# Forward pass of a network with attention, convolution, FFN and experts

A Trainium2 kernel in Tile, and a series of changes to it. Each change is traced through the code, then its result is given.

The kernel runs normalisation, projections, attention, a 31-tap convolution and feed-forward or expert layers over activations kept on chip. `slab` streams weights by `nc.sync.dma_start` into `raw` tiles; ScalarE rounds each to an F32R `hi` and VectorE writes the remainder `lo`. `mm3` and `mm3w` issue three matmuls per product (hi by hi, hi by lo, lo by hi) into `[128, 512]` fp32 PSUM tiles, four slots for tag `acc` and four for tag `mm`. Norms pass through `rsqrt` (in `conv` directly, otherwise by `rstd_of`), and the sigmoids of `mixer1`, `conv` and `ada_setup` through `sigmoid_`, on ScalarE and VectorE. Semaphores are generated from the recorded reads and writes of each tile, and tiles of one tag take turns in its slots.

## The inputs

The reference program's inputs, by name, type and shape:

~~~text
x: float32 [1, 256, 1024]
positions: int32 [1, 256]
attn_norm_g: float32 [2, 1024]
ffn_norm_g: float32 [2, 1024]
w_in: float32 [2, 1024, 2328]
w_out: float32 [2, 1024, 1024]
q_norm_g: float32 [2, 64]
k_norm_g: float32 [2, 3, 64]
cmp_pos_k: float32 [2, 32, 64]
cmp_w1_k: float32 [2, 2048, 128]
cmp_w2_k: float32 [2, 128, 64]
cmp_pos_v: float32 [2, 32, 64]
cmp_w1_v: float32 [2, 2048, 128]
cmp_w2_v: float32 [2, 128, 64]
conv_w: float32 [2, 31, 512]
conv_b: float32 [2, 512]
conv_ln_g: float32 [2, 512]
conv_ln_b: float32 [2, 512]
ffn_w_gate: float32 [1, 1024, 3584]
ffn_w_up: float32 [1, 1024, 3584]
ffn_w_down: float32 [1, 3584, 1024]
moe_router: float32 [1, 1024, 8]
moe_w_gate: float32 [1, 8, 1024, 3584]
moe_w_up: float32 [1, 8, 1024, 3584]
moe_w_down: float32 [1, 8, 3584, 1024]
c_2: float32 [1, 1024]
ctx_2: float32 [1, 256, 1024]
c_ctx_2: float32 [1024]
w_ada_2: float32 [2, 1024, 6144]
b_ada_2: float32 [2, 6144]
g_mix_2: float32 [2, 1024]
g_ffn_2: float32 [2, 1024]
w_gate_up_2: float32 [2, 1024, 5632]
w_down_2: float32 [2, 2816, 1024]
swa_w_qkv_2: float32 [1, 1024, 1536]
swa_g_q_2: float32 [1, 64]
swa_g_k_2: float32 [1, 64]
swa_sink_2: float32 [1, 16]
swa_w_o_2: float32 [1, 1024, 1024]
na_w_qkv_2: float32 [1, 1024, 3072]
na_g_q_2: float32 [1, 64]
na_g_k_2: float32 [1, 64]
na_rpb_2: float32 [1, 16, 15, 31]
na_w_o_2: float32 [1, 1024, 1024]
pool_w_2: float32 [0, 4, 256, 256]
pool_b_2: float32 [0, 4, 256]
pool_scale_2: float32 [0, 1024]
mla_w_a_2: float32 [0, 1024, 416]
mla_g_cq_2: float32 [0, 256]
mla_g_ckv_2: float32 [0, 128]
mla_w_uq_2: float32 [0, 256, 1536]
mla_w_ukv_2: float32 [0, 128, 2048]
mla_g_q_2: float32 [0, 96]
mla_g_k_2: float32 [0, 96]
mla_w_o_2: float32 [0, 1024, 1024]
~~~

## The kernel

This version passes the check below. Parts that the changes do not touch are left out, as marked.

~~~python
from contextlib import ExitStack
import math
import numpy as np
import concourse.bass as bass
import concourse.tile as tile
from concourse import mybir
F32 = mybir.dt.float32
F32R = mybir.dt.float32r
BF16 = mybir.dt.bfloat16
I32 = mybir.dt.int32
AF = mybir.ActivationFunctionType
OP = mybir.AluOpType
AX = mybir.AxisListType
PSUM = bass.MemoryType.PSUM
D = 1024
S = 256
HD = 64
EPS = 1e-6
NEG = -1e30
DFF = 3584
DFF2 = 2816
NE = 8
CONST_COLS = {}
# ... lines 24 to 26 left out
    def add(name, a):
        nonlocal pos
        a = np.asarray(a, np.float32).reshape(128, -1)
        CONST_COLS[name] = (pos, pos + a.shape[1])
        pos += a.shape[1]
        parts.append(a)
# ... lines 33 to 67 left out
CONSTS = _const_array()
def bc(ap, shape):
    return ap.to_broadcast(shape)
class Net:
    def __init__(self, tc, ctx, a, out):
# ... lines 73 to 77 left out
        P = lambda name, **kw: ctx.enter_context(tc.tile_pool(name=name, **kw))
# ... lines 79 to 84 left out
    def acc(self, name="acc"):
        return self.ps.tile([128, 512], F32, tag="acc", bufs=4, name=name)
    def mm(self, name="mm", dt=F32):
        return self.ps.tile([128, 512], dt, tag="mm", bufs=4, name=name)
    def slab(self, src, nk, n, name="w"):
        nc = self.nc
        res = []
        for k0 in range(0, nk, 4):
            raw = self.wp.tile([128, 4, 512], F32, tag="raw", bufs=self.nraw, name=name + "_raw")
            kk = min(4, nk - k0)
            nc.sync.dma_start(raw[:, :kk, :n], src[k0 * 128:(k0 + kk) * 128, :].rearrange("(k p) n -> p k n", p=128))
            for i in range(0, kk, 2):
                hi = self.wp.tile([128, 2, 512], F32R, tag="whi", bufs=self.nhi, name=name + "_hi")
                lo = self.wp.tile([128, 2, 512], F32R, tag="wlo", bufs=self.nhi, name=name + "_lo")
                nc.scalar.activation(hi[:, :, :n], raw[:, i:i + 2, :n], AF.Copy)
                nc.vector.tensor_tensor(lo[:, :, :n], raw[:, i:i + 2, :n], hi[:, :, :n].bitcast(F32), op=OP.subtract)
                for k in range(2):
                    res.append((hi[:, k, :n], lo[:, k, :n]))
        return res
    def mm3(self, out, lh, ll, rh, rl, start, stop, **kw):
        mm = self.nc.tensor.matmul
        mm(out, lh, rh, start=start, stop=False, **kw)
        mm(out, lh, rl, start=False, stop=False, **kw)
        mm(out, ll, rh, start=False, stop=stop, **kw)
    def split(self, hi, lo, src):
        self.nc.scalar.activation(hi, src, AF.Copy)
        self.nc.vector.tensor_tensor(lo, src, hi.bitcast(F32), op=OP.subtract)
    def setup(self):
        nc, a, const = self.nc, self.a, self.const
        cw = CONST_COLS["above"][0]
        self.cst = const.tile([128, cw], F32, name="cst")
        nc.sync.dma_start(self.cst[:, :128], a["consts"][:, :128])
        nc.sync.dma_start(self.cst[:, 128:], a["consts"][:, 128:cw])
        tmp = self.wp.tile([128, 384], F32, tag="raw", bufs=self.nraw, name="cst2")
        nc.sync.dma_start(tmp, a["consts"][:, cw:])
        c = {k: self.cst[:, v[0]:v[1]] if v[0] < cw else tmp[:, v[0] - cw:v[1] - cw] for k, v in CONST_COLS.items()}
        self.c = c
        self.ident = c["ident"]
        self.identr = const.tile([128, 128], F32R, name="identr")
        nc.vector.tensor_copy(self.identr, self.ident)
        self.flipr = const.tile([128, 128], F32R, name="flipr")
        nc.vector.tensor_copy(self.flipr, c["flip"])
        self.identb = const.tile([128, 128], BF16, name="identb")
        nc.vector.tensor_copy(self.identb, self.ident)
        self.above = const.tile([128, 128], BF16, name="aboveb")
        nc.vector.tensor_copy(self.above, c["above"])
        self.below = const.tile([128, 128], BF16, name="belowb")
        nc.vector.tensor_copy(self.below, c["below"])
        self.trib = const.tile([128, 128], BF16, name="trib")
        nc.vector.tensor_copy(self.trib, c["tri"])
        self.onesb = const.tile([128, 128], BF16, name="onesb")
        nc.vector.memset(self.onesb, 1.0)
        self.mean512 = const.tile([128, 128], F32, name="mean512")
        nc.vector.memset(self.mean512, 1.0 / 512)
        rows = self.wp.tile([128, 128], F32, tag="raw", bufs=self.nraw, name="rows")
# ... lines 140 to 143 left out
        self.cols = const.tile([128, 128], F32, name="cols")
        def add(key, src, n):
            nonlocal r
            nc.gpsimd.dma_start(rows[r:r + n, :], src)
            self.col[key] = self.cols[:, r:r + n]
            self.col_at[key] = r
            r += n
# ... lines 151 to 166 left out
        cwr = self.wp.tile([62, 512], F32, tag="raw", bufs=self.nraw, name="cwr")
        nc.gpsimd.dma_start(cwr, a["conv_w"].rearrange("l k c -> (l k) c"))
        self.convw = const.tile([128, 4, 62], F32, name="convw")
        for j in range(4):
            pt = self.mm()
            nc.tensor.transpose(pt[:, :62], cwr[:, j * 128:(j + 1) * 128], self.ident[:62, :62])
            nc.vector.tensor_copy(self.convw[:, j, :], pt[:, :62])
        self.rope_tables()
        self.ada_setup()
    def alloc_pT(self, pool):
        self.pT = []
        for i in range(2):
            h = pool.tile([128, 4, 256], F32R, name=f"pTh{i}")
            l = pool.tile([128, 4, 256], F32R, name=f"pTl{i}")
            self.nc.gpsimd.memset(h.bitcast(F32), 0.0)
            self.nc.gpsimd.memset(l.bitcast(F32), 0.0)
            self.pT.append((h, l))
        self.ipt = 0
    def rope_tables(self):
        nc, a, const = self.nc, self.a, self.const
        pi = const.tile([128, 3], I32, name="pos_i")
        nc.vector.memset(pi, 0)
        pos = a["positions"]
        nc.gpsimd.dma_start(pi[:, 0:2], pos.rearrange("o (t p) -> p (o t)", p=128))
        for h in range(2):
            nc.gpsimd.dma_start(pi[15 * h:15 * h + 15, 2:3],
                                bass.AP(tensor=pos.tensor, offset=pos.offset + 31, ap=[[16, 15], [1, 1]]))
        pf = const.tile([128, 3], F32, name="pos_f")
        nc.vector.tensor_copy(pf, pi)
        ang = const.tile([128, 3, 8], F32, name="ang")
        nc.vector.tensor_tensor(ang, bc(pf[:, :, None], [128, 3, 8]), bc(self.c["invf"][:, None, :], [128, 3, 8]),
                                op=OP.mult)
        self.rope1 = const.tile([128, 2, 3, 8], F32, name="rope1")
        two_pi = 2 * math.pi
        c1 = 6.28125
        c2 = float(np.float32(np.round((two_pi - c1) * 2 ** 21) / 2 ** 21))
        c3 = two_pi - c1 - c2
        magic = 1.5 * 2 ** 23
        for i, shift in ((0, 0.25), (1, 0.0)):
            n = const.tile([128, 3, 8], F32, name=f"turn{i}")
            r = const.tile([128, 3, 8], F32, name=f"red{i}")
            nc.vector.tensor_scalar(n, ang, 1 / two_pi, shift, op0=OP.mult, op1=OP.add)
            nc.vector.tensor_scalar(n, n, magic, None, op0=OP.add)
            nc.vector.tensor_scalar(n, n, magic, None, op0=OP.subtract)
            nc.vector.scalar_tensor_tensor(r, n, -c1, ang, op0=OP.mult, op1=OP.add)
            nc.vector.scalar_tensor_tensor(r, n, -c2, r, op0=OP.mult, op1=OP.add)
            nc.vector.scalar_tensor_tensor(r, n, -c3, r, op0=OP.mult, op1=OP.add)
            if i == 0:
                nc.vector.tensor_scalar(r, r, math.pi / 2, None, op0=OP.add)
            lim = 3.14159
            nc.vector.tensor_scalar(r, r, lim, -lim, op0=OP.min, op1=OP.max)
            nc.scalar.activation(self.rope1[:, i], r, AF.Sin)
    def rstd_of(self, ss, shape, n, name="rstd"):
        nc = self.nc
        r = self.small.tile(shape, F32, tag=f"rstd{shape[-1]}", name=name)
        v = self.small.tile(shape, F32, tag=f"var{shape[-1]}", name="var")
        nc.vector.tensor_scalar(v, ss, 1.0 / n, EPS, op0=OP.mult, op1=OP.add)
        self.rsqrt(r, v, self.small.tile(shape, F32, tag=f"rst{shape[-1]}", name="rst"))
        return r
    def rsqrt(self, r, v, t):
        nc = self.nc
        nc.scalar.activation(r, v, AF.Ln)
        nc.scalar.activation(r, r, AF.Exp, scale=-0.5)
        nc.vector.scalar_tensor_tensor(t, r, -0.5, r, op0=OP.mult, op1=OP.mult)
        nc.vector.tensor_tensor(t, t, v, op=OP.mult)
        nc.vector.scalar_tensor_tensor(r, t, 1.5, r, op0=OP.add, op1=OP.mult)
    def row_rstd(self, x, pool):
        nc = self.nc
        sq = pool.tile([128, D], F32, tag="s4", bufs=3, name="sqj")
        ss = self.small.tile([128, 1], F32, name="ss")
        nc.scalar.activation(sq, x, AF.Square, accum_out=ss)
        return self.rstd_of(ss, [128, 1], D)
    def to_T(self, hi, lo, src, t, T=None):
        nc = self.nc
        for h in range(2):
            pt = self.mm("xt")
            for k in range(4):
                nc.tensor.transpose(pt[:, k * 128:(k + 1) * 128], src[:, (4 * h + k) * 128:(4 * h + k + 1) * 128],
                                    self.ident)
            v = pt.rearrange("p (k t) -> p k t", k=4)
            self.split(hi[:, 4 * h:4 * h + 4, t * 128:(t + 1) * 128], lo[:, 4 * h:4 * h + 4, t * 128:(t + 1) * 128], v)
    def brow(self, pool, src, n, tag, bufs=1, eng=None):
        t = pool.tile([128, n], F32, tag=tag, bufs=bufs, name=tag)
        (eng or self.nc.gpsimd).dma_start(t, bass.AP(tensor=src.tensor, offset=src.offset, ap=[[0, 128], [1, n]]))
        return t
    def head_rms(self, pool, v, gains, tag):
        nc = self.nc
        H = v.shape[1]
        sq = pool.tile([128, H, HD], F32, tag="hsq", bufs=1, name="hsq")
        nc.scalar.activation(sq, v, AF.Square)
        ss = self.small.tile([128, H], F32, tag=f"hss{H}", name="hss")
        nc.vector.tensor_reduce(ss, sq, axis=AX.X, op=OP.add)
        r = self.rstd_of(ss, [128, H], HD)
        nc.vector.tensor_tensor(v, v, bc(r[:, :, None], [128, H, HD]), op=OP.mult)
        for h0, h1, g in gains:
            nc.vector.tensor_tensor(v[:, h0:h1], v[:, h0:h1], bc(g[:, None, :], [128, h1 - h0, HD]), op=OP.mult)
    def sigmoid_(self, out, x, tmp):
        nc = self.nc
        nc.scalar.activation(tmp, x, AF.Exp, scale=-1.0)
        nc.vector.tensor_scalar(tmp, tmp, 1.0, None, op0=OP.add)
        nc.vector.reciprocal(out, tmp)
    def mixer1(self, l):
        nc, a, tc = self.nc, self.a, self.tc
        P = 128
        x = self.x
        with ExitStack() as es:
            pool = es.enter_context(tc.tile_pool(name=f"mix{l}", bufs=1))
# ... lines 274 to 277 left out
            xh = pool.tile([P, 8, S], F32R, name="xh")
            xl = pool.tile([P, 8, S], F32R, name="xl")
            for t in range(2):
                r = self.row_rstd(x[:, t], pool)
                xs = pool.tile([P, D], F32, tag="s4", bufs=3, name="xs")
# ... lines 283 to 285 left out
            hp = pool.tile([P, 4, 30 + S], F32, name="hpad")
            nc.gpsimd.memset(hp[:, :, :30], 0.0)
            wa = self.slab(w_in[:, 1304:1816], 8, 512, "wa")
            wg = self.slab(w_in[:, 1816:2328], 8, 512, "wg")
            for j in range(4):
# ... lines 291 to 295 left out
                sg = pool.tile([P, S], F32, tag="sg", bufs=1, name="sg")
                self.sigmoid_(sg, pt[:, 256:512], sg)
                nc.vector.tensor_tensor(hp[:, j, 30:], pt[:, 0:256], sg, op=OP.mult)
            pr = pool.tile([P, 2, 12, HD], F32, name="pr")
            cv = pool.tile([P, 2, 4, HD], F32, name="cv")
            v = pool.tile([P, 2, 2, 2, HD], F32, name="v")
            gt = pool.tile([P, 2, 24], F32, name="gates")
# ... lines 303 to 312 left out
            for t in range(2):
# ... lines 314 to 319 left out
                self.sigmoid_(gt[:, t], pt[:, 256:280], gt[:, t])
# ... lines 321 to 328 left out
            qT = pool.tile([P, 8, S], F32R, name="qT")
            kT = pool.tile([P, 2, 2, 2, S], F32R, name="kT")
            for t in range(2):
                self.head_rms(pool, pr[:, t], [(0, 8, qg), (8, 10, kg[:, 64:128]), (10, 12, kg[:, 128:192])], "h1")
                self.rope16(pool, pr[:, t], self.rope1[:, 0, t], self.rope1[:, 1, t], P)
                hl = pool.tile([P, 8, 2, HD], F32R, tag="s4", bufs=3, name="hl")
# ... lines 335 to 342 left out
                kl = pool.tile([P, 4, 2, 2, HD], F32R, tag="s4", bufs=3, name="kl")
# ... lines 344 to 353 left out
            vz_h = pool.tile([P, 2, 2, 5, HD], F32R, name="vzh")
            vz_l = pool.tile([P, 2, 2, 5, HD], F32R, name="vzl")
# ... lines 356 to 359 left out
            mh = pool.tile([P, 8, S], F32R, tag="xh", name="mixh")
            ml = pool.tile([P, 8, S], F32R, tag="xl", name="mixl")
            pch = pool.tile([P, S], F32R, name="pch")
            pcl = pool.tile([P, S], F32R, name="pcl")
            ptc = self.mm("pct")
            for t in range(2):
# ... lines 366 to 370 left out
                pc = pool.tile([P, 8, 16], F32, tag="pc", bufs=2, name="pc")
# ... lines 372 to 375 left out
                mx = self.small.tile([P, 8], F32, tag="cmx", name="cmx")
                nc.vector.tensor_reduce(mx, pc[:, :, :15], axis=AX.X, op=OP.max)
                nc.vector.tensor_scalar(mx, mx, -1e25, None, op0=OP.max)
                nc.vector.tensor_tensor(pc[:, :, :15], pc[:, :, :15], bc(mx[:, :, None], [P, 8, 15]), op=OP.subtract)
                nc.scalar.activation(pc[:, :, :15], pc[:, :, :15], AF.Exp, scale=0.125)
                sm = self.small.tile([P, 8], F32, tag="csm", name="csm")
                nc.vector.tensor_reduce(sm, pc[:, :, :15], axis=AX.X, op=OP.add)
                nc.vector.tensor_scalar(sm, sm, 1.1754943508222875e-38, None, op0=OP.max)
                nc.vector.reciprocal(sm, sm)
                g3 = gt[:, t].rearrange("p (h b) -> p h b", b=3)
                nc.vector.tensor_tensor(sm, sm, g3[:, :, 0], op=OP.mult)
                nc.vector.tensor_tensor(pc[:, :, :15], pc[:, :, :15], bc(sm[:, :, None], [P, 8, 15]), op=OP.mult)
                nc.tensor.transpose(ptc[:, t * P:(t + 1) * P], pc.rearrange("p h n -> p (h n)"), self.ident)
            self.split(pch, pcl, ptc[:, :S])
            for c in range(4):
# ... lines 391 to 394 left out
                for j in range(2):
                    h = 2 * c + j
                    pth, ptl = self.attn1_head(pool, h, kv, qT, kT, gt)
                    for br in range(2):
                        for kc in range(2):
# ... lines 400 to 404 left out
                self.split(mh[:, c, :], ml[:, c, :], po[:, :S])
            self.conv(l, pool, hp, mh, ml)
            for n in range(2):
                w = self.slab(a["w_out"][l][:, n * 512:(n + 1) * 512], 8, 512, "wo")
# ... lines 409 to 416 left out
    def mm3w(self, out, wh, wl, xh, xl, start, stop, **kw):
        mm = self.nc.tensor.matmul
        mm(out, wh, xh, start=start, stop=False, **kw)
        mm(out, wh, xl, start=False, stop=False, **kw)
        mm(out, wl, xh, start=False, stop=stop, **kw)
    def rope16(self, pool, v, cos, sin, np_):
        nc = self.nc
        H = v.shape[1]
        t1 = pool.tile([128, H, 8], F32, tag="ra", bufs=1, name="ra")[:np_]
        t2 = pool.tile([128, H, 8], F32, tag="rb", bufs=1, name="rb")[:np_]
        t3 = pool.tile([128, H, 8], F32, tag="rc", bufs=1, name="rc")[:np_]
        cb = bc(cos[:np_, None, :], [np_, H, 8])
        sb = bc(sin[:np_, None, :], [np_, H, 8])
        x1, x2 = v[:, :, 0:8], v[:, :, 8:16]
        nc.vector.tensor_tensor(t1, x1, sb, op=OP.mult)
        nc.vector.tensor_tensor(t2, x2, sb, op=OP.mult)
        nc.vector.tensor_tensor(t3, x1, cb, op=OP.mult)
        nc.vector.tensor_tensor(x1, t3, t2, op=OP.subtract)
        nc.vector.tensor_tensor(t3, x2, cb, op=OP.mult)
        nc.vector.tensor_tensor(x2, t3, t1, op=OP.add)
    def attn1_head(self, pool, h, kv, qT, kT, gt):
        nc = self.nc
        P = 128
        mx = self.small.tile([P, 2, 2], F32, tag="amx", name="amx")
        sm = self.small.tile([P, 2, 2], F32, tag="asm", name="asm")
        p = pool.tile([P, 2, 2, S], F32, tag="p", bufs=2, name="p")
        for t in range(2):
# ... lines 444 to 452 left out
            for b in range(2):
                nc.scalar.activation(p[:, t, b, :w], sc[:, b, :w], AF.Exp, bias=mx[:, t, b:b + 1], scale=0.125,
                                     accum_out=sm[:, t, b:b + 1])
            nc.vector.reciprocal(sm[:, t], sm[:, t])
            nc.vector.tensor_tensor(sm[:, t], sm[:, t], gt[:, t, 3 * h + 1:3 * h + 3], op=OP.mult)
            for b in range(2):
                nc.vector.tensor_scalar(p[:, t, b, :w], p[:, t, b, :w], sm[:, t, b:b + 1], None, op0=OP.mult)
# ... lines 460 to 470 left out
    def compress(self, l, pool, cv, kg):
        nc, a = self.nc, self.a
        P = 128
        R = self.wp.tile([P, 2, 16, 32], F32, tag="raw", bufs=self.nraw, name="cmpr")
# ... lines 475 to 489 left out
        for i, nm in enumerate(("k", "v")):
            nc.vector.tensor_copy(R[:, i, :, 30:31], self.col[("cmp_pos_" + nm, l)][:, :, None])
            w1 = self.wp.tile([P, 16, P], F32, tag="raw", bufs=self.nraw, name="cw1")
# ... lines 493 to 497 left out
        w2 = pool.tile([P, 2, HD], F32, name="cw2")
# ... lines 499 to 501 left out
        pos = self.small.tile([P, 2], F32, tag="cpos", name="cpos")
        nc.vector.tensor_copy(pos, hv[:, :, 30])
        hx = pool.tile([P, 2, 30], F32, name="cmphx")
        nc.vector.tensor_tensor(hx, hv[:, :, :30], bc(pos[:, :, None], [P, 2, 30]), op=OP.add)
        t1 = pool.tile([P, 2, 30], F32, name="cmpt1")
        nc.vector.tensor_tensor(t1, hx, hx, op=OP.mult)
        nc.vector.tensor_scalar(t1, t1, 0.044715, 1.0, op0=OP.mult, op1=OP.add)
        nc.vector.tensor_tensor(t1, t1, hx, op=OP.mult)
        nc.scalar.activation(t1, t1, AF.Exp, scale=-2.0 * math.sqrt(2.0 / math.pi))
        nc.vector.tensor_scalar(t1, t1, 1.0, None, op0=OP.add)
        nc.vector.reciprocal(t1, t1)
        nc.vector.tensor_tensor(hx, hx, t1, op=OP.mult)
        pk = self.mm("kc")
        nc.tensor.matmul(pk[:30, :HD], hx[:, 0], w2[:, 0], start=True, stop=True)
        kc = pool.tile([P, 1, HD], F32, name="kc")
# ... lines 517 to 519 left out
        kl = pool.tile([P, 2, 2, HD], F32R, name="kcl")
# ... lines 521 to 525 left out
        kcT = pool.tile([P, 2, 2, 16], F32R, name="kcT")
# ... lines 527 to 529 left out
        gr = pool.tile([P, 4, 2, 16], F32, name="gvr")
# ... lines 531 to 534 left out
        w2d = pool.tile([P, 2, HD], F32, name="w2d")
# ... lines 536 to 539 left out
        vf = pool.tile([P, P], F32, name="vcf")
        nc.vector.tensor_tensor(vf, pv[:, :P], self.c["blockdiag"], op=OP.mult)
        vh = pool.tile([P, P], F32R, name="vch")
        vl = pool.tile([P, P], F32R, name="vcl")
        self.split(vh, vl, vf)
        return kcT, (vh, vl)
    def head_rms30(self, pool, kc, g):
        nc = self.nc
        sq = pool.tile([128, HD], F32, name="sq30")
        ss = self.small.tile([128, 1], F32, tag="ss30", name="ss30")
        nc.scalar.activation(sq[:30], kc[:30, 0], AF.Square, accum_out=ss[:30])
        r = self.rstd_of(ss[:30], [30, 1], HD)
        nc.vector.scalar_tensor_tensor(kc[:30, 0], kc[:30, 0], r, g[:30], op0=OP.mult, op1=OP.mult)
    def conv(self, l, pool, hp, mh, ml):
        nc = self.nc
        P = 128
        y = pool.tile([P, 4, S], F32, name="cy")
        cb = self.col[("conv_b", l)]
        for j in range(4):
            nc.vector.tensor_scalar(y[:, j], hp[:, j, 0:S], self.convw[:, j, 31 * l:31 * l + 1], cb[:, j:j + 1],
                                    op0=OP.mult, op1=OP.add)
            for k in range(1, 31):
                nc.vector.scalar_tensor_tensor(y[:, j], hp[:, j, k:k + S], self.convw[:, j, 31 * l + k:31 * l + k + 1],
                                               y[:, j], op0=OP.mult, op1=OP.add)
        pm = self.mm("cmean")
# ... lines 565 to 567 left out
        sq = pool.tile([P, 4, S], F32, tag="s4", bufs=3, name="csq")
        nc.scalar.activation(sq, y, AF.Square)
        pv = self.mm("cvar")
        for j in range(4):
            nc.tensor.matmul(pv[:, :S], self.mean512, sq[:, j], start=j == 0, stop=j == 3)
        rs = pool.tile([P, 3, S], F32, tag="s4", bufs=3, name="crs")
        nc.vector.tensor_scalar(rs[:, 1], pv[:, :S], EPS, None, op0=OP.add)
        self.rsqrt(rs[:, 0], rs[:, 1], rs[:, 2])
        rs = rs[:, 0]
# ... lines 577 to 580 left out
        self.sigmoid_(sq, y, sq)
        nc.vector.tensor_tensor(y, y, sq, op=OP.mult)
        self.split(mh[:, 4:8, :], ml[:, 4:8, :], y)
    def ffn_in(self, xh, xl, wg, wu, T, hh, hl, pool):
        nc = self.nc
        P = 128
        nj = wg[0][0].shape[-1] // P
        si = []
        for w in (wg, wu):
            bk = [self.mm("gu")[:, :T] for _ in range(nj)]
            for k in range(8):
                for j in range(nj):
                    js = slice(j * P, (j + 1) * P)
                    self.mm3w(bk[j], w[k][0][:, js], w[k][1][:, js], xh[:, k, :T], xl[:, k, :T], k == 0, k == 7)
            for j in range(nj):
                if w is wg:
                    si.append(pool.tile([P, T], F32, tag="silu", bufs=4, name="silu"))
                    nc.scalar.activation(si[j], bk[j], AF.Silu)
                else:
                    nc.vector.tensor_tensor(si[j], si[j], bk[j], op=OP.mult)
                    self.split(hh[:, j, :T], hl[:, j, :T], si[j])
    def ffn1(self):
        nc, a, tc = self.nc, self.a, self.tc
        P = 128
        x = self.x
        with tc.tile_pool(name="ffn1", bufs=1) as pool:
            g_row = self.brow(pool, a["ffn_norm_g"][0], D, "s4", 3)
            xh = pool.tile([P, 8, S], F32R, name="xh")
            xl = pool.tile([P, 8, S], F32R, name="xl")
            for t in range(2):
                r = self.row_rstd(x[:, t], pool)
                xs = pool.tile([P, D], F32, tag="s4", bufs=3, name="xs")
# ... lines 613 to 617 left out
            def down(s, hh, hl):
                for n in range(2):
                    w = self.slab(wd[s * 512:(s + 1) * 512, n * 512:(n + 1) * 512], 4, 512, "wd")
                    for t in range(2):
                        for k in range(4):
                            self.mm3(acc[t][n], hh[:, k, t * P:(t + 1) * P], hl[:, k, t * P:(t + 1) * P], w[k][0],
                                     w[k][1], s == 0 and k == 0, s == ns - 1 and k == 3)
            prev = None
            for s in range(ns):
                hh = pool.tile([P, 4, S], F32R, tag="hh", bufs=2, name="hh")
                hl = pool.tile([P, 4, S], F32R, tag="hl", bufs=2, name="hl")
                c = slice(s * 512, (s + 1) * 512)
                sg = self.slab(wg[:, c], 8, 512, "wg")
                su = self.slab(wu[:, c], 8, 512, "wu")
                self.ffn_in(xh, xl, sg, su, S, hh, hl, pool)
                if prev:
                    down(*prev)
# ... lines 635 to 640 left out
    def moe(self):
        nc, a, tc = self.nc, self.a, self.tc
        P = 128
        x = self.x
        wg, wu, wd = a["moe_w_gate"][0], a["moe_w_up"][0], a["moe_w_down"][0]
        with tc.tile_pool(name="moe", bufs=1) as pool:
            g_row = self.brow(pool, a["ffn_norm_g"][1], D, "s4", 3)
            th = pool.tile([P, 2, D], F32R, name="th")
            tl = pool.tile([P, 2, D], F32R, name="tl")
            oh = pool.tile([P, 2, NE, P], F32R, name="oh")
            ohT = pool.tile([P, NE, 2, P], F32R, name="ohT")
            gate = pool.tile([P, 2, NE], F32, name="gate")
            pos = pool.tile([P, 2, NE], F32, name="pos")
            cnt = pool.tile([P, 1], I32, name="cnt")
            with tc.tile_pool(name="route", bufs=1) as rp:
                xh = rp.tile([P, 8, S], F32R, name="xh")
                xl = rp.tile([P, 8, S], F32R, name="xl")
                for t in range(2):
                    r = self.row_rstd(x[:, t], pool)
                    xs = pool.tile([P, D], F32, tag="s4", bufs=3, name="xs")
# ... lines 661 to 674 left out
    def overflow(self, th, tl, pos, gate, cnt):
        nc, a, tc = self.nc, self.a, self.tc
        P = 128
# ... lines 678 to 681 left out
        with tc.If(most > P):
            with tc.tile_pool(name="over", bufs=1) as pool:
                no = pool.tile([P, 1], F32, name="no")
                nc.vector.memset(no, -1.0)
                with tc.For_i(0, NE, 1) as e:
                    nc.vector.tensor_scalar(no, no, 1.0, None, op0=OP.add)
                    pick = pool.tile([P, NE], F32, name="pick")
                    nc.vector.tensor_scalar(pick, self.c["iota"][:, :NE], no, None, op0=OP.is_equal)
                    pe = pool.tile([P, 2, 2], F32, name="pe")
                    tmp = pool.tile([P, 2, NE], F32, name="ptmp")
                    for i, z in enumerate((pos, gate)):
                        nc.vector.tensor_tensor(tmp, z, bc(pick[:, None, :], [P, 2, NE]), op=OP.mult)
                        nc.vector.tensor_reduce(pe[:, i], tmp, axis=AX.X, op=OP.add)
                    nc.vector.tensor_scalar(pe[:, 0], pe[:, 0], -128.0, None, op0=OP.add)
                    oh = pool.tile([P, 2, P], F32R, name="ooh")
                    ohT = pool.tile([P, 2, P], F32R, name="oohT")
# ... lines 698 to 703 left out
                    eh = pool.tile([P, 8, P], F32R, name="oeh")
                    el = pool.tile([P, 8, P], F32R, name="oel")
# ... lines 706 to 716 left out
                    for s in range(ns):
                        c = slice(s * 512, (s + 1) * 512)
                        h = pool.tile([P, 512], F32, name="oh_")
# ... lines 720 to 728 left out
                        hh = pool.tile([P, 4, P], F32R, name="ohh")
                        hl = pool.tile([P, 4, P], F32R, name="ohl")
# ... lines 731 to 739 left out
                    yh = pool.tile([P, 512], F32R, name="oyh")
                    yl = pool.tile([P, 512], F32R, name="oyl")
# ... lines 742 to 750 left out
    def route(self, rp, xh, xl, gate, pos, cnt):
        nc, a = self.nc, self.a
        P = 128
        rw = rp.tile([P, 8, NE], F32, name="rw")
        nc.gpsimd.dma_start(rw, a["moe_router"][0].rearrange("(k p) e -> p k e", p=P))
        rh = rp.tile([P, 8, NE], F32R, name="rh")
        rl = rp.tile([P, 8, NE], F32R, name="rl")
# ... lines 758 to 761 left out
        lT = rp.tile([NE, S], F32, name="lT")
# ... lines 763 to 766 left out
        lg = rp.tile([P, 2, NE], F32, name="lg")
        nc.vector.tensor_copy(lg, pt[:, :2 * NE].rearrange("p (t e) -> p t e", t=2))
        gr = rp.tile([P, 2, NE, NE], F32, name="gr")
        eq = rp.tile([P, 2, NE, NE], F32, name="eq")
# ... lines 771 to 777 left out
        rk = rp.tile([P, 2, NE], F32, name="rk")
        nc.vector.tensor_reduce(rk, gr, axis=AX.X, op=OP.add)
        sel = rp.tile([P, 2, NE], F32, name="sel")
        nc.vector.tensor_scalar(sel, rk, 1.5, None, op0=OP.is_lt)
        selb = rp.tile([P, 2, NE], BF16, name="selb")
# ... lines 783 to 792 left out
        cf = rp.tile([P, 1], F32, name="cf")
        nc.vector.tensor_reduce(cf, pp[:, 16:24], axis=AX.X, op=OP.max)
        nc.vector.tensor_copy(cnt, cf)
        mx = rp.tile([P, 2], F32, name="lmx")
        nc.vector.tensor_reduce(mx, lg, axis=AX.X, op=OP.max)
        nc.vector.tensor_tensor(gate, lg, bc(mx[:, :, None], [P, 2, NE]), op=OP.subtract)
        nc.scalar.activation(gate, gate, AF.Exp)
        nc.vector.tensor_tensor(gate, gate, sel, op=OP.mult)
        nc.vector.tensor_reduce(mx, gate, axis=AX.X, op=OP.add)
        nc.vector.reciprocal(mx, mx)
        nc.vector.tensor_tensor(gate, gate, bc(mx[:, :, None], [P, 2, NE]), op=OP.mult)
    def one_hot(self, oh, ohT, pos, e0):
        nc = self.nc
        P = 128
# ... lines 807 to 817 left out
    def experts(self, pool, th, tl, oh, ohT, gate):
        nc, a = self.nc, self.a
        P = 128
# ... lines 821 to 824 left out
        def gather(e):
            eh = pool.tile([P, 8, 2 * P], F32R, tag="eh", bufs=1, name="eh")
            el = pool.tile([P, 8, 2 * P], F32R, tag="el", bufs=1, name="el")
# ... lines 828 to 837 left out
        def proj(w, e):
            pt = self.mm("gu")
            eh, el = xe[e]
            for k in range(8):
                self.mm3(pt, eh[:, k, :], el[:, k, :], w[k][0], w[k][1], k == 0, k == 7)
            return pt
        def turn(s, h):
            hh = pool.tile([P, 4, P], F32R, tag="hh", bufs=2, name="hh")
            hl = pool.tile([P, 4, P], F32R, tag="hl", bufs=2, name="hl")
            pt = self.mm("ht")
            for j in range(4):
                nc.tensor.transpose(pt[:, j * P:(j + 1) * P], h[:, j * P:(j + 1) * P], self.ident)
            self.split(hh, hl, pt.rearrange("p (j t) -> p j t", j=4))
            return hh, hl
        def down(e, s, hT):
            if s == 0:
                ya[e] = [self.acc("y0"), self.acc("y1")]
            hh, hl = hT
            for n in range(2):
                w = self.slab(wd[e][s * 512:(s + 1) * 512, n * 512:(n + 1) * 512], 4, 512, "wd")
                for k in range(4):
                    self.mm3(ya[e][n], hh[:, k, :], hl[:, k, :], w[k][0], w[k][1], s == 0 and k == 0,
                             s == ns - 1 and k == 3)
        def combine(e):
            yh = pool.tile([P, D], F32R, tag="yh", bufs=1, name="yh")
            yl = pool.tile([P, D], F32R, tag="yl", bufs=1, name="yl")
# ... lines 864 to 875 left out
        for e in range(NE):
            if e % 2 == 0:
                gather(e)
            for s in range(ns):
                c = slice(s * 512, (s + 1) * 512)
                pg = proj(self.slab(wg[e][:, c], 8, 512, "wg"), e)
                h = pool.tile([P, 512], F32, tag="h", bufs=2, name="h")
# ... lines 883 to 895 left out
    def ada_setup(self):
        nc, const = self.nc, self.const
        self.cond = const.tile([128, 8, 32], F32, name="cond")
        nc.gpsimd.memset(self.cond, 0.0)
        sg = const.tile([128, 16], F32, name="condsg")
        i0 = self.col["c"]
        both = self.cols[:, self.col_at["c"]:self.col_at["c"] + 16]
        self.sigmoid_(sg, both, sg)
        nc.vector.tensor_tensor(self.cond[:, :, 0:2].rearrange("p k i -> p i k"),
                                both.rearrange("p (i k) -> p i k", i=2), sg.rearrange("p (i k) -> p i k", i=2),
                                op=OP.mult)
        self.sel = const.tile([128, 2], F32, name="sel")
        nc.vector.tensor_reduce(self.sel, self.ident.rearrange("p (j i) -> p i j", j=4)[:, 0:2, :], axis=AX.X, op=OP.add)
        self.mod = self.dram.tile([2, 2, 6 * D], F32, name="mod")
    def ada(self, i):
        nc, a = self.nc, self.a
        with self.tc.tile_pool(name=f"ada{i}", bufs=1) as pool:
            for s in range(12):
                c = slice(s * 512, (s + 1) * 512)
                pt = self.mm("ada")
                for k0 in range(0, 8, 4):
                    raw = self.wp.tile([128, 4, 512], F32, tag="raw", bufs=self.nraw, name="wada")
# ... lines 918 to 921 left out
                part = pool.tile([128, 512], F32, tag="part", bufs=2, name="part")
# ... lines 923 to 925 left out
                brow = pool.tile([2, 512], F32, tag="brow", bufs=2, name="brow")
# ... lines 927 to 929 left out
                if s // 2 in (1, 4):
                    gr = pool.tile([2, 512], F32, tag="grow2", bufs=2, name="grow2")
# ... lines 932 to 935 left out
    def mod_row(self, pool, i, who, part, tag, bufs):
        return self.brow(pool, self.mod[i, who, part * D:(part + 1) * D], D, tag, bufs)
    def modulate_T(self, i, who, part, h, xh, xl, t0):
        nc = self.nc
        with self.tc.tile_pool(name=f"mod{i}{who}{part}", bufs=1) as pool:
            ra = self.mod_row(pool, i, who, part + 1, "ra", 1)
            rb = self.mod_row(pool, i, who, part, "rb", 1)
            for t in range(2):
                xs = pool.tile([128, D], F32, tag="xs", bufs=2, name="xs")
                ss = self.small.tile([128, 1], F32, tag="ss", name="ss")
                nc.scalar.activation(xs, h[:, t], AF.Square, accum_out=ss)
                r = self.rstd_of(ss, [128, 1], D)
                nc.vector.scalar_tensor_tensor(xs, h[:, t], r, ra, op0=OP.mult, op1=OP.mult)
                nc.vector.tensor_tensor(xs, xs, rb, op=OP.add)
                self.to_T(xh, xl, xs, t0 + t)
    def proj_tok(self, w, xh, xl, tiles, n):
        bk = [self.acc("pj") for _ in tiles]
        for k in range(len(w)):
            for b, t in zip(bk, tiles):
                self.mm3(b[:, :n], xh[:, k, t * 128:(t + 1) * 128], xl[:, k, t * 128:(t + 1) * 128], w[k][0], w[k][1],
                         k == 0, k == len(w) - 1)
        return bk
    def rope_axial(self, pool, v, t):
        nc = self.nc
        H = v.shape[1]
# ... lines 961 to 963 left out
        t1, t2, t3 = (pool.tile([128, 8, 2, 16], F32, tag=f"rx{i}", bufs=1, name=f"rx{i}")[:, :H] for i in range(3))
        v5 = v.rearrange("p h (a x f) -> p h a x f", a=2, x=2)
        x1, x2 = v5[:, :, :, 0], v5[:, :, :, 1]
        nc.vector.tensor_tensor(t1, x1, sb, op=OP.mult)
        nc.vector.tensor_tensor(t2, x2, sb, op=OP.mult)
        nc.vector.tensor_tensor(t3, x1, cb, op=OP.mult)
        nc.vector.tensor_tensor(x1, t3, t2, op=OP.subtract)
        nc.vector.tensor_tensor(t3, x2, cb, op=OP.mult)
        nc.vector.tensor_tensor(x2, t3, t1, op=OP.add)
    def values(self, pool, v, n, tag):
        nc = self.nc
        kc = v.shape[1]
        z = []
        for part in "hl":
            z.append(pool.tile([128, kc, 2 * n + 1, HD], F32R, tag=tag + part, bufs=1, name=tag + part))
            nc.gpsimd.memset(z[-1].bitcast(F32), 0.0)
        self.split(z[0][:, :, 1:2 * n:2], z[1][:, :, 1:2 * n:2], v)
        return z
    def softmax_T(self, p, n, w, nm, sm, extra=None):
        nc = self.nc
        if extra is not None:
            nc.vector.tensor_tensor(sm, sm, extra, op=OP.add)
        nc.vector.reciprocal(sm, sm)
        for t in range(n):
            nc.vector.tensor_scalar(p[:, t, :w], p[:, t, :w], sm[:, t:t + 1], None, op0=OP.mult)
    def pv(self, out, p, kcs, zv, off, kv0, first, last, pool, perm):
        nc = self.nc
        P = 128
        for i in range(0, len(kcs), 2):
# ... lines 993 to 996 left out
            ph = pool.tile([P, 2, 256], F32R, tag="pTh", bufs=3, name="pTh")
            pl = pool.tile([P, 2, 256], F32R, tag="pTl", bufs=3, name="pTl")
# ... lines 999 to 1005 left out
    def swa(self, hc):
        nc, a, tc = self.nc, self.a, self.tc
        P = 128
        x = self.x
        with ExitStack() as es:
            pool = es.enter_context(tc.tile_pool(name="swa", bufs=1))
            xh = pool.tile([P, 8, 512], F32R, tag="xh", name="xh")
            xl = pool.tile([P, 8, 512], F32R, tag="xl", name="xl")
# ... lines 1014 to 1018 left out
            nsink = pool.tile([P, 16], F32, name="nsink")
            nc.vector.tensor_scalar(nsink, sink, -1.0, None, op0=OP.mult)
            wq = a["swa_w_qkv_2"][0]
            kv = pool.tile([P, 4, 8, HD], F32, name="kv")
            qr = pool.tile([P, 4, 16, HD], F32, name="qr")
# ... lines 1024 to 1039 left out
            pool = es2.enter_context(tc.tile_pool(name="swa_a", bufs=1))
            mh = main.tile([P, 8, 512], F32R, tag="xh", name="mh")
            ml = main.tile([P, 8, 512], F32R, tag="xl", name="ml")
            for g in range(4):
                kT = pool.tile([P, 2, 512], F32R, tag="kT", bufs=2, name="kT")
                kl = pool.tile([P, 4, 2, 2, HD], F32R, tag="kl", bufs=1, name="kl")
# ... lines 1046 to 1053 left out
                qT = pool.tile([P, 4, 512], F32R, tag="qT", bufs=1, name="qT")
                for t in range(4):
                    ql = pool.tile([P, 4, 2, HD], F32R, tag="ql", bufs=2, name="ql")
# ... lines 1057 to 1076 left out
            pool = es.enter_context(tc.tile_pool(name="swa_o", bufs=1))
# ... lines 1078 to 1084 left out
    def gated_add(self, pool, xs, y, g):
        nc = self.nc
        t = pool.tile([128, 512], F32, tag="ga", bufs=2, name="ga")
        nc.vector.tensor_tensor(t, y, g, op=OP.mult)
        nc.vector.tensor_tensor(xs, t, xs, op=OP.add)
    def swa_probs(self, pool, hg, rows, sink, nsink):
        nc = self.nc
        P = 128
        w = rows[0][4] - rows[0][3]
        p = pool.tile([P, 2, 512], F32, tag="p", bufs=2, name="p")
        mx = self.small.tile([P, 2], F32, tag="amx", name="amx")
        sm = self.small.tile([P, 2], F32, tag="asm", name="asm")
        es = self.small.tile([P, 2], F32, tag="aes", name="aes")
# ... lines 1098 to 1115 left out
        for i in range(2):
            nc.scalar.activation(p[:, i, :w], bk[i], AF.Exp, bias=mx[:, i:i + 1], scale=0.125, accum_out=sm[:, i:i + 1])
        nc.scalar.activation(es, mx, AF.Exp, bias=sink[:, hg:hg + 1])
        self.softmax_T(p, 2, w, mx, sm, es)
        return p
    def na(self, hc):
        nc, a, tc = self.nc, self.a, self.tc
        P = 128
        x = self.x
        with ExitStack() as es:
            pool = es.enter_context(tc.tile_pool(name="na", bufs=1))
            xh = pool.tile([P, 8, 512], F32R, tag="xh", name="xh")
            xl = pool.tile([P, 8, 512], F32R, tag="xl", name="xl")
# ... lines 1129 to 1134 left out
            qr = pool.tile([P, 2, 16, HD], F32, name="qr")
            kr = pool.tile([P, 4, 16, HD], F32, name="kr")
            vr = pool.tile([P, 4, 16, HD], F32, name="vr")
# ... lines 1138 to 1146 left out
            pool = es2.enter_context(tc.tile_pool(name="na_a", bufs=1))
            mh = main.tile([P, 8, 256], F32R, tag="xh", name="mh")
            ml = main.tile([P, 8, 256], F32R, tag="xl", name="ml")
            rpb = a["na_rpb_2"][0]
            for c in range(8):
                nb = pool.tile([P, 2, 6, 64], F32, tag="nb", bufs=1, name="nb")
# ... lines 1153 to 1159 left out
                qT = pool.tile([P, 2, 2, 256], F32R, tag="qT", bufs=1, name="qT")
                for t in range(2):
                    ql = pool.tile([P, 2, 3, HD], F32R, tag="ql", bufs=1, name="ql")
# ... lines 1163 to 1172 left out
                kT = pool.tile([P, 2, 512], F32R, tag="kT", bufs=1, name="kT")
                for h in range(2):
                    kl = pool.tile([P, 4, 2, HD], F32R, tag="kl", bufs=1, name="kl")
# ... lines 1176 to 1181 left out
                for h in range(2):
                    zv = self.values(pool, vr[:, :, 2 * c + h:2 * c + h + 1], 1, "zv")
                    p = pool.tile([P, 2, 512], F32, tag="p", bufs=2, name="p")
                    mx = self.small.tile([P, 2], F32, tag="amx", name="amx")
                    sm = self.small.tile([P, 2], F32, tag="asm", name="asm")
                    for t in range(2):
# ... lines 1188 to 1193 left out
                        nc.vector.tensor_scalar(mx[:, t:t + 1], mx[:, t:t + 1], -1.0, None, op0=OP.mult)
                        nc.scalar.activation(p[:, t], s, AF.Exp, bias=mx[:, t:t + 1], accum_out=sm[:, t:t + 1])
                    self.softmax_T(p, 2, 512, mx, sm)
                    self.pv(po[:, 0:256], p, [0, 1, 2, 3], zv, h, 0, h == 0, h == 1, pool, self.c["flip"])
                self.split(mh[:, c, :], ml[:, c, :], po[:, :256])
            es2.close()
            pool = es.enter_context(tc.tile_pool(name="na_o", bufs=1))
# ... lines 1201 to 1206 left out
    def ffn2(self, i, hc):
        nc, a, tc = self.nc, self.a, self.tc
        P = 128
        T = 512 if hc is not None else 256
        nt = T // P
        x = self.x
        with tc.tile_pool(name=f"ffn2{i}", bufs=1) as pool:
            xh = pool.tile([P, 8, T], F32R, name="xh")
            xl = pool.tile([P, 8, T], F32R, name="xl")
# ... lines 1216 to 1219 left out
            y = pool.tile([P, nt, D], F32, name="y")
            cuts = [(c, min(512, DFF2 - c)) for c in range(0, DFF2, 512)]
            def down(s, c, n, hh, hl):
                for o in range(2):
                    w = self.slab(wd[c:c + n, o * 512:(o + 1) * 512], n // P, 512, "wd")
                    for t, b in enumerate(self.proj_tok(w, hh, hl, range(nt), 512)):
                        ys = y[:, t, o * 512:(o + 1) * 512]
                        if s == 0:
                            nc.vector.tensor_copy(ys, b)
                        else:
                            nc.vector.tensor_tensor(ys, b, ys, op=OP.add)
            prev = None
            for s, (c, n) in enumerate(cuts):
                hh = pool.tile([P, 4, T], F32R, tag="hh", bufs=2, name="hh")
                hl = pool.tile([P, 4, T], F32R, tag="hl", bufs=2, name="hl")
                sg = self.slab(wgu[:, c:c + n], 8, n, "wg")
                su = self.slab(wgu[:, DFF2 + c:DFF2 + c + n], 8, n, "wu")
                self.ffn_in(xh, xl, sg, su, T, hh, hl, pool)
# ... lines 1238 to 1249 left out
    def run(self, stage=99, first=1):
# ... lines 1251 to 1253 left out
        self.x = self.xp.tile([128, 2, D], F32, name="x")
# ... lines 1255 to 1257 left out
        for st in range(first, 9):
# ... lines 1259 to 1268 left out
            elif st == 5:
                self.ada(0)
                self.ada(1)
                self.hc = self.xp.tile([128, 2, D], F32, name="hc")
# ... lines 1273 to 1283 left out
def body(tc, args, out, stage=99, first=1):
    with ExitStack() as ctx:
        Net(tc, ctx, args, out).run(stage, first)
_INS = ["x", "positions", "attn_norm_g", "ffn_norm_g", "w_in", "w_out", "q_norm_g", "k_norm_g", "cmp_pos_k", "cmp_w1_k",
# ... lines 1288 to 1291 left out
def kernel(**inputs):
# ... lines 1293 to 1296 left out
    for name in _INS + ["consts"]:
        v = np.ascontiguousarray(CONSTS if name == "consts" else inputs[name])
        arrays[f"in_{name}_dram"] = v
        args[name] = nc.dram_tensor(f"in_{name}_dram", v.shape, mybir.dt.from_np(v.dtype), kind="ExternalInput").ap()
    out = nc.dram_tensor("out_0_dram", (1, S, D), F32, kind="ExternalOutput").ap()
# ... lines 1302 to 1306 left out
~~~

## The check

Each version is built for the chip and then run in the instruction-level simulator with its race detector on. The run must end, and the outputs must be finite and agree with the reference within bounds. A version can fail by a data race (a PSUM bank conflict among them), a semaphore race, a deadlock, NaN or inf, wrong values, a read of memory that it has not written, or a refusal by the build. The simulator fills memory that was never written with NaN and refuses most reads of bytes that still belong to an earlier tile. Tile gives a tile its slot at its first write; tiles of one tag take their slots in the order in which the code first writes them, while other ready work may be reordered; a deadlock over slots is found when the kernel is built.

## Change 1, to the kernel above

~~~diff
--- before.py
+++ after.py
@@ -170,7 +170,7 @@
         for j in range(4):
             pt = self.mm()
             nc.tensor.transpose(pt[:, :62], cwr[:, j * 128:(j + 1) * 128], self.ident[:62, :62])
-            nc.vector.tensor_copy(self.convw[:, j, :], pt[:, :62])
+            nc.vector.tensor_scalar(self.convw[:, j, :], pt[:, :62], 0.5, None, op0=OP.mult)
         self.rope_tables()
         self.ada_setup()
     def alloc_pT(self, pool):
@@ -217,19 +217,19 @@
             nc.vector.tensor_scalar(r, r, lim, -lim, op0=OP.min, op1=OP.max)
             nc.scalar.activation(self.rope1[:, i], r, AF.Sin)
     def rstd_of(self, ss, shape, n, name="rstd"):
-        nc = self.nc
         r = self.small.tile(shape, F32, tag=f"rstd{shape[-1]}", name=name)
         v = self.small.tile(shape, F32, tag=f"var{shape[-1]}", name="var")
-        nc.vector.tensor_scalar(v, ss, 1.0 / n, EPS, op0=OP.mult, op1=OP.add)
+        self.nc.vector.tensor_scalar(v, ss, 1.0 / n, EPS, op0=OP.mult, op1=OP.add)
         self.rsqrt(r, v, self.small.tile(shape, F32, tag=f"rst{shape[-1]}", name="rst"))
         return r
     def rsqrt(self, r, v, t):
         nc = self.nc
-        nc.scalar.activation(r, v, AF.Ln)
-        nc.scalar.activation(r, r, AF.Exp, scale=-0.5)
-        nc.vector.scalar_tensor_tensor(t, r, -0.5, r, op0=OP.mult, op1=OP.mult)
-        nc.vector.tensor_tensor(t, t, v, op=OP.mult)
-        nc.vector.scalar_tensor_tensor(r, t, 1.5, r, op0=OP.add, op1=OP.mult)
+        nc.vector.tensor_scalar(t.bitcast(I32), v.bitcast(I32), 1, None, op0=OP.arith_shift_right)
+        nc.vector.tensor_scalar(r.bitcast(I32), t.bitcast(I32), -1.0, float(0x5F3759DF), op0=OP.mult, op1=OP.add)
+        for _ in range(3):
+            nc.vector.scalar_tensor_tensor(t, r, -0.5, r, op0=OP.mult, op1=OP.mult)
+            nc.vector.tensor_tensor(t, t, v, op=OP.mult)
+            nc.vector.scalar_tensor_tensor(r, t, 1.5, r, op0=OP.add, op1=OP.mult)
     def row_rstd(self, x, pool):
         nc = self.nc
         sq = pool.tile([128, D], F32, tag="s4", bufs=3, name="sqj")
@@ -260,11 +260,10 @@
         nc.vector.tensor_tensor(v, v, bc(r[:, :, None], [128, H, HD]), op=OP.mult)
         for h0, h1, g in gains:
             nc.vector.tensor_tensor(v[:, h0:h1], v[:, h0:h1], bc(g[:, None, :], [128, h1 - h0, HD]), op=OP.mult)
-    def sigmoid_(self, out, x, tmp):
-        nc = self.nc
-        nc.scalar.activation(tmp, x, AF.Exp, scale=-1.0)
-        nc.vector.tensor_scalar(tmp, tmp, 1.0, None, op0=OP.add)
-        nc.vector.reciprocal(out, tmp)
+    def sigmoid_(self, out, x):
+        nc = self.nc
+        nc.scalar.activation(out, x, AF.Tanh, scale=0.5)
+        nc.vector.tensor_scalar(out, out, 0.5, 0.5, op0=OP.mult, op1=OP.add)
     def mixer1(self, l):
         nc, a, tc = self.nc, self.a, self.tc
         P = 128
@@ -294,8 +293,8 @@
                         self.mm3w(pt[:, o:o + S], w[k][0][:, j * P:(j + 1) * P], w[k][1][:, j * P:(j + 1) * P],
                                   xh[:, k, :], xl[:, k, :], k == 0, k == 7)
                 sg = pool.tile([P, S], F32, tag="sg", bufs=1, name="sg")
-                self.sigmoid_(sg, pt[:, 256:512], sg)
-                nc.vector.tensor_tensor(hp[:, j, 30:], pt[:, 0:256], sg, op=OP.mult)
+                nc.scalar.activation(sg, pt[:, 256:512], AF.Tanh, scale=0.5)
+                nc.vector.scalar_tensor_tensor(hp[:, j, 30:], sg, 1.0, pt[:, 0:256], op0=OP.add, op1=OP.mult)
             pr = pool.tile([P, 2, 12, HD], F32, name="pr")
             cv = pool.tile([P, 2, 4, HD], F32, name="cv")
             v = pool.tile([P, 2, 2, 2, HD], F32, name="v")
@@ -317,7 +316,7 @@
                              k == 0, k == 7)
                 nc.vector.tensor_copy(pr[:, t, 10:12].rearrange("p h d -> p (h d)"), pt[:, :128])
                 nc.vector.tensor_copy(v[:, t, 1].rearrange("p h d -> p (h d)"), pt[:, 128:256])
-                self.sigmoid_(gt[:, t], pt[:, 256:280], gt[:, t])
+                self.sigmoid_(gt[:, t], pt[:, 256:280])
             w0 = self.slab(w_in[:, 0:512], 8, 512, "wq")
             for t in range(2):
                 pt = self.mm("pq")
@@ -507,9 +506,8 @@
         nc.vector.tensor_tensor(t1, hx, hx, op=OP.mult)
         nc.vector.tensor_scalar(t1, t1, 0.044715, 1.0, op0=OP.mult, op1=OP.add)
         nc.vector.tensor_tensor(t1, t1, hx, op=OP.mult)
-        nc.scalar.activation(t1, t1, AF.Exp, scale=-2.0 * math.sqrt(2.0 / math.pi))
-        nc.vector.tensor_scalar(t1, t1, 1.0, None, op0=OP.add)
-        nc.vector.reciprocal(t1, t1)
+        nc.scalar.activation(t1, t1, AF.Tanh, scale=math.sqrt(2.0 / math.pi))
+        nc.vector.tensor_scalar(t1, t1, 0.5, 0.5, op0=OP.mult, op1=OP.add)
         nc.vector.tensor_tensor(hx, hx, t1, op=OP.mult)
         pk = self.mm("kc")
         nc.tensor.matmul(pk[:30, :HD], hx[:, 0], w2[:, 0], start=True, stop=True)
@@ -578,7 +576,8 @@
         for j in range(4):
             nc.vector.tensor_scalar(y[:, j], y[:, j], self.col[("conv_ln_g", l)][:, j:j + 1],
                                     self.col[("conv_ln_b", l)][:, j:j + 1], op0=OP.mult, op1=OP.add)
-        self.sigmoid_(sq, y, sq)
+        nc.scalar.activation(sq, y, AF.Tanh, scale=0.5)
+        nc.vector.tensor_scalar(sq, sq, 0.5, 0.5, op0=OP.mult, op1=OP.add)
         nc.vector.tensor_tensor(y, y, sq, op=OP.mult)
         self.split(mh[:, 4:8, :], ml[:, 4:8, :], y)
     def ffn_in(self, xh, xl, wg, wu, T, hh, hl, pool):
@@ -900,7 +899,7 @@
         sg = const.tile([128, 16], F32, name="condsg")
         i0 = self.col["c"]
         both = self.cols[:, self.col_at["c"]:self.col_at["c"] + 16]
-        self.sigmoid_(sg, both, sg)
+        self.sigmoid_(sg, both)
         nc.vector.tensor_tensor(self.cond[:, :, 0:2].rearrange("p k i -> p i k"),
                                 both.rearrange("p (i k) -> p i k", i=2), sg.rearrange("p (i k) -> p i k", i=2),
                                 op=OP.mult)
~~~

The change computes `rsqrt` by an integer-shift seed with three Newton steps, computes the sigmoids and the `compress` GELU through `AF.Tanh`, and moves a factor 0.5 from the `sg` gate into `convw`. Two things are to be checked: whether the I32 `tensor_scalar` pair leaves a seed in `r` from which three steps converge, and whether every product of `convw` with `hp` carries exactly one 0.5.

`rstd_of` and `conv` add EPS, 1e-6, to a mean of squares, so `v` is positive and the shift by 1 leaves a pattern below 2^30. The Trainium skill's page "VectorE: DVE Perf Modes" states that integers are converted and computed in fp32. Rounding costs at most 32 for the pattern, 64 for `float(0x5F3759DF)` and 64 for the result: 160 units of 2^-23, about 2e-5, beside the seed's own 3.4 %. A step turns error e into about 1.5e²: 1.8e-3, 4.7e-6, 3.4e-11. Three steps converge to fp32 resolution.

`hp[:, j, 30:]` receives `(sg + 1.0) * pt[:, 0:256]` with `sg` = tanh(x/2), which is twice the sigmoid product; its first 30 columns stay zero. `setup` writes all 62 `convw` columns once per `j`, times 0.5. `conv` uses one column per product, for tap 0 and taps 1 to 30, and adds `cb` outside it. So 0.5 times 2 is exactly 1 everywhere.

The remaining sigmoids are 0.5·tanh(x/2) + 0.5, and the GELU factor 0.5·tanh(z) + 0.5 equals 1/(1 + exp(-2z)).

Verdict: it passes the check.

Result: the version passed the check.

## Change 2, to the kernel above

~~~diff
--- before.py
+++ after.py
@@ -507,9 +507,8 @@
         nc.vector.tensor_tensor(t1, hx, hx, op=OP.mult)
         nc.vector.tensor_scalar(t1, t1, 0.044715, 1.0, op0=OP.mult, op1=OP.add)
         nc.vector.tensor_tensor(t1, t1, hx, op=OP.mult)
-        nc.scalar.activation(t1, t1, AF.Exp, scale=-2.0 * math.sqrt(2.0 / math.pi))
-        nc.vector.tensor_scalar(t1, t1, 1.0, None, op0=OP.add)
-        nc.vector.reciprocal(t1, t1)
+        nc.scalar.activation(t1, t1, AF.Tanh, scale=math.sqrt(2.0 / math.pi))
+        nc.vector.tensor_scalar(t1, t1, 0.5, 0.5, op0=OP.mult, op1=OP.add)
         nc.vector.tensor_tensor(hx, hx, t1, op=OP.mult)
         pk = self.mm("kc")
         nc.tensor.matmul(pk[:30, :HD], hx[:, 0], w2[:, 0], start=True, stop=True)
~~~

The change computes the GELU factor in `compress` with `AF.Tanh` and one `tensor_scalar`, in place of `AF.Exp`, an add and a reciprocal. Two things are to be checked: whether the new scale and the 0.5, 0.5 pair give the same function of `t1` as before, and whether the in-place `tensor_scalar` on `t1` is ordered after the activation and before the multiply into `hx`.

Before the activation, `t1` holds u = hx·(1 + 0.044715·hx²). The removed lines formed 1/(1 + exp(-2z)) with z = sqrt(2/π)·u. The new activation takes scale `math.sqrt(2.0 / math.pi)` without the factor -2, so it yields tanh(z), and the `tensor_scalar` forms 0.5·tanh(z) + 0.5. Multiplying numerator and denominator of 1/(1 + exp(-2z)) by exp(z) gives exp(z)/(exp(z) + exp(-z)), which is the same expression. At z = 0 both give 0.5, and the limits are 0 and 1 on the two sides. The function of `t1` is unchanged.

ScalarE writes `t1`; VectorE then reads and writes `t1` in the `tensor_scalar`, and VectorE reads it again in `nc.vector.tensor_tensor(hx, hx, t1, op=OP.mult)`. All three name the whole tile, so each read after a write is a recorded dependency that gets its wait, including the one between the two VectorE instructions. Input and output of the in-place instruction are the same 60 elements per partition, so each element is replaced only by its own result. The multiply takes the finished factor.

Verdict: it passes the check.

Result: the version passed the check.

## Change 3, on top of change 1

~~~diff
--- before.py
+++ after.py
@@ -506,8 +506,9 @@
         nc.vector.tensor_tensor(t1, hx, hx, op=OP.mult)
         nc.vector.tensor_scalar(t1, t1, 0.044715, 1.0, op0=OP.mult, op1=OP.add)
         nc.vector.tensor_tensor(t1, t1, hx, op=OP.mult)
-        nc.scalar.activation(t1, t1, AF.Tanh, scale=math.sqrt(2.0 / math.pi))
-        nc.vector.tensor_scalar(t1, t1, 0.5, 0.5, op0=OP.mult, op1=OP.add)
+        nc.scalar.activation(t1, t1, AF.Exp, scale=-2.0 * math.sqrt(2.0 / math.pi))
+        nc.vector.tensor_scalar(t1, t1, 1.0, None, op0=OP.add)
+        nc.vector.reciprocal(t1, t1)
         nc.vector.tensor_tensor(hx, hx, t1, op=OP.mult)
         pk = self.mm("kc")
         nc.tensor.matmul(pk[:30, :HD], hx[:, 0], w2[:, 0], start=True, stop=True)
~~~

The change computes the GELU factor in `compress` with `AF.Exp`, an add of 1.0 and a reciprocal, in place of `AF.Tanh` and one `tensor_scalar`. Two things are to be checked: whether the scale `-2.0 * math.sqrt(2.0 / math.pi)` followed by the reciprocal gives the same factor as the tanh form, and whether `t1` stays finite after the reciprocal for every argument `AF.Exp` receives.

`t1` holds u = hx·(1 + 0.044715·hx²) when the activation reads it. With z = sqrt(2/π)·u, the scale `-2.0 * math.sqrt(2.0 / math.pi)` makes Exp produce exp(-2z); the add and `nc.vector.reciprocal(t1, t1)` then give 1/(1 + exp(-2z)). The version it starts from formed 0.5·tanh(z) + 0.5, and tanh(z) = 2/(1 + exp(-2z)) - 1, so halving and adding 0.5 leaves 1/(1 + exp(-2z)). The factor is the same.

Exp returns no negative value, so after the add of 1.0 the denominator is at least 1 and division by zero cannot occur. For large positive u, Exp falls to 0 and the factor is 1. For negative u the scaled argument passes fp32's limit of about 88.7 only when u is below about -55.6, that is hx below about -10. In fp32 arithmetic Exp there gives a huge number or infinity, and the reciprocal is a vanishing number or 0, which is also the limit of the GELU factor, but an inf from Exp can itself fail the check. For hx above about -10, `t1` stays between 0 and 1, so the multiply into `hx` stays finite. The passing kernel above has the same three lines.

Verdict: it passes the check.

Result: the version passed the check.

## Change 4, to the kernel above

~~~diff
--- before.py
+++ after.py
@@ -225,11 +225,12 @@
         return r
     def rsqrt(self, r, v, t):
         nc = self.nc
-        nc.scalar.activation(r, v, AF.Ln)
-        nc.scalar.activation(r, r, AF.Exp, scale=-0.5)
-        nc.vector.scalar_tensor_tensor(t, r, -0.5, r, op0=OP.mult, op1=OP.mult)
-        nc.vector.tensor_tensor(t, t, v, op=OP.mult)
-        nc.vector.scalar_tensor_tensor(r, t, 1.5, r, op0=OP.add, op1=OP.mult)
+        nc.vector.tensor_scalar(t.bitcast(I32), v.bitcast(I32), 1, None, op0=OP.arith_shift_right)
+        nc.vector.tensor_scalar(r.bitcast(I32), t.bitcast(I32), -1.0, float(0x5F3759DF), op0=OP.mult, op1=OP.add)
+        for _ in range(3):
+            nc.vector.scalar_tensor_tensor(t, r, -0.5, r, op0=OP.mult, op1=OP.mult)
+            nc.vector.tensor_tensor(t, t, v, op=OP.mult)
+            nc.vector.scalar_tensor_tensor(r, t, 1.5, r, op0=OP.add, op1=OP.mult)
     def row_rstd(self, x, pool):
         nc = self.nc
         sq = pool.tile([128, D], F32, tag="s4", bufs=3, name="sqj")
~~~

The change replaces the `AF.Ln` and `AF.Exp` seed in `rsqrt` with an integer shift, multiply and add on I32 views, and runs three Newton steps instead of one. Two things are to be checked: whether the multiply and add with `float(0x5F3759DF)` leave in `r` the bits of a usable seed, and whether three steps bring `r` within the bounds for every `v`.

`v` reaches `rsqrt` with EPS already added to a mean of squares, in `rstd_of` and in `conv`, so its sign bit is 0 and the arithmetic shift by 1 simply halves the pattern. For v = 1 that is 532676608. The Trainium skill's page "VectorE: DVE Perf Modes" states that integers become fp32, exact only below 2^24. The multiply by -1.0 is exact; the pattern, below 2^30, rounds by at most 32, and the constant and the sum, below 2^31, by at most 64 each. The sum is a whole number, so the store through `r.bitcast(I32)` keeps it. The bits are off by at most 160 of 2^23, about 2e-5: a usable seed.

Read as F32, that seed is within 3.5 % of v^-0.5. Each pass forms r·(1.5 - 0.5·v·r²), which turns relative error e into about 1.5e², whatever `v` is: 1.8e-3, then 5e-6, then 4e-11. The last is far below fp32's 6e-8, so only ordinary rounding remains. `t` is rewritten at the start of each pass, after the shifted pattern has been consumed, and `v` is never written.

Verdict: it passes the check.

Result: the version passed the check.
